# A change to a kernel

A Trainium2 kernel in Tile. Each change is traced through the code before it is run; then its result is given, and at the end why.

## The inputs

From the reference program:

~~~python
D_MODEL = 1024
BATCH = 1
SEQ = 1024
DEPTH = 1
CHUNK = 64
MIX_WIDTH = D_MODEL
CONV_WIDTH = MIX_WIDTH // 2
CONV_KSIZE = 31
RW_WIDTH = MIX_WIDTH - CONV_WIDTH
RW_HEAD_DIM = 64
RW_HEADS = RW_WIDTH // RW_HEAD_DIM
LORA_W = 64
LORA_A = 64
LORA_G = 128
RW_PROJ = 3 * RW_WIDTH + LORA_W + LORA_A + LORA_G
IN_PROJ = 2 * CONV_WIDTH + RW_PROJ
PEER_HEADS = 8
PEER_NKEYS = 128
PEER_TOPK = 16
PEER_QDIM = 256
PEER_N_EXPERTS = PEER_NKEYS * PEER_NKEYS
PEER_TOKEN_BLOCK = 128
ALPHA = (2.0 * DEPTH) ** 0.25
BETA = (8.0 * DEPTH) ** -0.25
LN_EPS = 1e-5
GN_EPS = 64e-5
kernel_name = "hybrid_conv_rwkv7_peer_deepnorm_adaln"
~~~

The reference program's inputs, by name, type and shape:

~~~text
x: float32 [1, 1024, 1024]
c: float32 [1, 1024]
cond_w: float32 [1024, 6144]
cond_b: float32 [6144]
w_in: float32 [1024, 2816]
mu_shift: float32 [1792]
conv_w: float32 [31, 512]
conv_b: float32 [512]
conv_ln_g: float32 [512]
conv_ln_b: float32 [512]
rw_w0: float32 [512]
rw_w2: float32 [64, 512]
rw_a0: float32 [512]
rw_a2: float32 [64, 512]
rw_g2: float32 [128, 512]
rw_kk: float32 [512]
rw_ka: float32 [512]
rw_rk: float32 [8, 64]
rw_lnx_g: float32 [512]
rw_lnx_b: float32 [512]
w_out: float32 [1024, 1024]
ln1_g: float32 [1024]
ln1_b: float32 [1024]
peer_wq: float32 [1024, 2048]
peer_k1: float32 [8, 128, 128]
peer_k2: float32 [8, 128, 128]
peer_u: float32 [16384, 1024]
peer_v: float32 [16384, 1024]
ln2_g: float32 [1024]
ln2_b: float32 [1024]
~~~

## The kernel

This version passes the check below. Parts that the changes do not touch are left out, as marked.

~~~python
import math
from contextlib import ExitStack, nullcontext
import numpy as np
import concourse.bass as bass
import concourse.tile as tile
from concourse import mybir
from concourse._compat import with_exitstack
F32 = mybir.dt.float32
F32R = mybir.dt.float32r
BF = mybir.dt.bfloat16
I32 = mybir.dt.int32
U32 = mybir.dt.uint32
AF = mybir.ActivationFunctionType
OP = mybir.AluOpType
AX = mybir.AxisListType
PSUM = bass.MemoryType.PSUM
DRAM = bass.MemoryType.DRAM
S = 1024
D = 1024
KD = 8
CW = 512
KS = 31
NH = 8
TOPK = 16
NK = 128
ALPHA = 2.0 ** 0.25
LN_EPS = 1e-5
GN_EPS = 64e-5
CEXP = math.exp(-0.5)
HALF = 512
GT = 5, 6, 7
DT = [t for t in range(8) if t not in GT]
ND = 128 * len(DT)
NW = ND // 2 if ND > 512 else ND
PB = 256
REGIONS = [(0, 2, 16), (2, 2, 8), (4, 4, 4), (8, 8, 1)]
NCAND = sum(m * w for _, m, w in REGIONS)
TB = 32
GBUF = 6
AHEAD = 4
NMM = 3
PSG, PSD = 3, 3
SLOW = 4
GSTEP = 12
NTMP = 28
WRAW = 2
WSPLIT = 3
RUN = 4
HP = 'wq', 10
GPRI = 500
P2C = 1
NP2 = 12
PIN = 3
STEPS = 4, 3
RATES = 1.0, 1.0
NPAGE = 31
TSLOW = 2
TGATE = 12
CBUF = 4
GB = 3
ABUF = 6
VBUF = 4
COLS = [("cond_b", 48), ("mu", 14), ("conv_w", 4 * KS), ("conv_b", 4), ("cln_g", 4), ("cln_b", 4),
        ("w0", 4), ("a0", 4), ("kk", 4), ("ka", 4), ("rk", 4), ("gn_g", 4), ("gn_b", 4)]
COFF = {}
_o = 0
# ... lines 67 to 69 left out
NCOLS = _o
@with_exitstack
def layer_kernel(ctx, tc, x, cols, c_row, cond_w, w_in, w2a2, g2, w_out, ln_rows, wq, keys, peer_u, peer_ut, peer_v, peer_vt, out):
    nc = tc.nc
    V, A, G, T = nc.vector, nc.scalar, nc.gpsimd, nc.tensor
    ld = nc.sync.dma_start
    const = ctx.enter_context(tc.tile_pool(name="const", bufs=1))
    small = ctx.enter_context(tc.tile_pool(name="small", bufs=4))
    dram = ctx.enter_context(tc.tile_pool(name="dram", bufs=1, space=DRAM))
    colt = const.tile([128, NCOLS], F32)
    ld(colt, cols)
    def col(n, i=None):
        a, b = COFF[n]
        return colt[:, a:b] if i is None else colt[:, a + i:a + i + 1]
    ident = const.tile([128, 128], F32)
    iota = const.tile([128, 128], F32)
    G.iota(iota, pattern=[[1, 128]], base=0, channel_multiplier=0, allow_small_or_imprecise_dtypes=True)
    eps_ln = const.tile([128, 1], F32)
    V.memset(eps_ln, LN_EPS)
    eps_gn = const.tile([128, 1], F32)
    V.memset(eps_gn, GN_EPS)
    mod = const.tile([128, 48], F32)
    modp = const.tile([128, 8, 2], F32)
    wc = [const.tile([128, 4, 8], F32, name=f"wc{h}") for h in range(2)]
    last = const.tile([128, 14], F32)
    mod_d = dram.tile([6, 8, 128], F32, name="mod_d")
    dt = lambda shape, name, n: [dram.tile(shape, F32, name=f"{name}{i}") for i in range(n)]
# ... lines 97 to 105 left out
    h2t_d = dram.tile([2, KD, 128, ND], F32, name="h2t_d")
    sel_d = dt([3, 128, 128], "sel_d", 8)
    score_d = {t: [dram.tile([128, 512], F32, name=f"score_d{t}_{g}") for g in range(4)] for t in range(6, 8)}
    split_d, fetched = {}, {}
    GPART = [(0, ND // TB - 4), (ND // TB - 4, ND // TB - 1), (ND // TB - 1, ND // TB)]
    G_d = [dram.tile([32, 128, b - a, 4 * TB], F32, name=f"G_d{a}") for a, b in GPART]
    fex = ctx.enter_context(ExitStack())
    psum = fex.enter_context(tc.tile_pool(name="psum", bufs=NMM, space=PSUM))
    ws = fex.enter_context(tc.tile_pool(name="ws", bufs=2))
    pgp = fex.enter_context(tc.tile_pool(name="pgp", bufs=NPAGE))
    fet = fex.enter_context(ExitStack())
    fe = fet.enter_context(tc.tile_pool(name="fe", bufs=1))
    ji = fe.tile([128, 128], I32)
    G.iota(ji, pattern=[[1, 128]], base=0, channel_multiplier=-1)
    jf = fe.tile([128, 128], F32)
    V.tensor_copy(jf, ji)
    V.tensor_scalar(ident, jf, 0.0, None, op0=OP.is_equal)
    ones_h = fe.tile([128, 128], F32)
    V.memset(ones_h, 0.0)
    V.memset(ones_h[0:64, 0:64], 1.0)
    V.memset(ones_h[64:128, 64:128], 1.0)
    ones_m = fe.tile([128, 128], F32)
    V.memset(ones_m, 1.0 / CW)
    iota_q = const.tile([128, TOPK, TOPK], BF, name="iota_q")
    V.tensor_copy(iota_q, iota[:, :TOPK, None].to_broadcast([128, TOPK, TOPK]))
    def mm(w=512):
        return psum.tile([128, 512], F32, tag="mm", name="mm")[:, :w]
    def mgate():
        return (psg[0] if psg else psum).tile([128, 512], F32, tag="mgate", name="mgate", bufs=PSG if psg else 1)
    def page(name, dt=F32, w=512):
        return pgp.tile([128, max(w, 512)], dt, tag="pg", name=name)[:, :w]
    def load_raw(src):
        raw = fe.tile([128, KD, 128], F32, name="wraw", bufs=WRAW)
        ld(raw, src)
        return raw
    def load_split(src, j):
        both = ws.tile([128, 2, KD, 128], F32R, name="wsplit", bufs=WSPLIT)
        hi, lo = both[:, 0], both[:, 1]
        key = src.tensor.name, j
        if key in split_d:
            fetched[key] = ld(both.bitcast(F32), split_d[key])
        else:
            raw = load_raw(src[j])
            A.activation(hi, raw, AF.Copy)
            G.tensor_sub(lo, raw, hi.bitcast(F32))
            split_d[key] = dram.tile([128, 2, KD, 128], F32, name=f"split_{key[0]}{j}")
            ld(split_d[key], both.bitcast(F32))
        return hi, lo
    def proj(w, act, pt):
        whi, wlo = w
        ahi, alo = act
        i = 0
        for k in range(KD):
            for l, r in ((whi, ahi), (whi, alo), (wlo, ahi)):
                T.matmul(pt, l[:, k, :], r[k], start=i == 0, stop=i == 3 * KD - 1)
                i += 1
                yield
    def stats(parts):
        st = small.tile([128, 2, 6], F32, name="bnst")
        for i in range(2):
            V.bn_stats(st[:, i, :], parts[i])
        mv = small.tile([128, 2], F32, name="bnmv")
        V.bn_aggr(mv, st)
        rs = small.tile([128, 1], F32, name="rstd")
        nr = small.tile([128, 1], F32, name="rnew")
        A.activation(rs, mv[:, 1:2], AF.Sqrt, bias=eps_ln)
        V.reciprocal(rs, rs)
        V.tensor_mul(nr, rs, rs)
        V.tensor_scalar(mv[:, 1:2], mv[:, 1:2], LN_EPS, -0.5, op0=OP.add, op1=OP.mult)
        V.tensor_scalar(nr, nr, mv[:, 1:2], 1.5, op0=OP.mult, op1=OP.add)
        V.tensor_mul(rs, rs, nr)
        return mv[:, 0:1], rs
    def normalize(dst, src):
        m, r = stats(src)
        b = small.tile([128, 1], F32, name="nbias")
        V.scalar_tensor_tensor(b, m, -1.0, r, op0=OP.mult, op1=OP.mult)
        for d_, s_ in zip(dst, src):
            A.activation(d_, s_, AF.Identity, bias=b, scale=r)
    def to_channels(xn, shift, scale, hi, lo, keep=None, ks=range(KD), bank=None):
        n = 128 * len(xn)
        for k in ks:
            pt = (bank or mm)()[:, :n]
            for i, parts in enumerate(xn):
                T.transpose(pt[:, 128 * i:128 * i + 128], parts[k // 4][:, 128 * (k % 4):128 * (k % 4) + 128], ident)
            hf = page("hf", w=n)
            A.activation(hf, pt, AF.Identity, bias=shift(k), scale=scale(k))
            A.activation(hi[k], hf, AF.Copy)
            V.tensor_sub(lo[k], hf, hi[k].bitcast(F32))
            if keep:
                keep(k, hi[k], lo[k])
    def step(jobs):
        while jobs:
            try:
                next(jobs[0])
                return
            except StopIteration:
                jobs.pop(0)
    def drain(gen):
        for _ in gen:
            pass
    silc = fe.tile([128, D], F32)
    ld(silc, c_row.to_broadcast([128, D]))
    sc = fe.tile([128, D], F32)
    A.activation(sc, silc, AF.Sigmoid)
    V.tensor_mul(silc, sc, silc)
    def cond_some(js, pool=fe):
        for j in js:
            w = pool.tile([128, D], F32, tag="wraw", name="cw", bufs=WRAW if pool is fe else CBUF)
            ld(w, cond_w[j])
            with behind(0) if PIN & 2 else nullcontext():
                V.scalar_tensor_tensor(w, w, 1.0, silc, op0=OP.mult, op1=OP.mult, accum_out=mod[:, j:j + 1])
        cs = slice(js[0], js[-1] + 1, js[1] - js[0])
        V.tensor_add(mod[:, cs], mod[:, cs], col("cond_b")[:, cs])
    w2a2_t = fe.tile([128, 512], F32)
    g2_t = fe.tile([128, 512], F32)
    mask0 = fe.tile([128, HALF], F32)
    V.memset(mask0, 1.0)
    V.memset(mask0.rearrange("p (c t) -> p c t", t=64)[:, :, 0:1], 0.0)
    ubuf = [fe.tile([128, 4, KS - 1 + HALF], F32, name="u", bufs=1) for _ in range(1)][0]
    utail = fe.tile([128, 4, KS - 1], F32)
    G.memset(utail, 0.0)
    V.memset(last, 0.0)
    nmu = const.tile([128, 14], F32)
    V.tensor_scalar(nmu, col("mu"), -1.0, 1.0, op0=OP.mult, op1=OP.add)
    def load_x(t, pg_):
        parts = [pg_("xt") for _ in range(2)]
        for i in range(2):
            ld(parts[i], x[128 * t:128 * t + 128, 512 * i:512 * i + 512])
        return parts
    def inproj(h, ps, pg_):
        def m2():
            return ps.tile([128, 512], F32, name="m2") if h == 0 else mgate()
        def tp(name):
            return pg_.tile([128, 512], F32, tag="pg", name=name)
        tok = slice(HALF * h, HALF * h + HALF)
        xn = []
        hi = [page("hhi", F32R) for _ in range(KD)]
        lo = [page("hlo", F32R) for _ in range(KD)]
        shift, scale = lambda k: mod[:, k:k + 1], lambda k: modp[:, k, 0:1]
# ... lines 245 to 261 left out
        else:
            for g in range(2):
                xn = []
                for i in range(2):
                    parts = load_x(4 * h + 2 * g + i, tp)
                    normalize(parts, parts)
                    xn.append(parts)
                sl = slice(256 * g, 256 * g + 256)
                to_channels(xn, shift, scale, [t[:, sl] for t in hi], [t[:, sl] for t in lo])
                yield
        def tile_of(j):
            w = load_split(w_in, j)
            pt = mm()
            yield from proj(w, (hi, lo), pt)
            return pt
        def shifted(j):
            pt = yield from tile_of(j)
            p = fe.tile([128, 1 + HALF], F32, name="pshift", bufs=2)
            A.activation(p[:, 0:1], last[:, j - 8:j - 7], AF.Copy)
            A.activation(p[:, 1:], pt, AF.Copy)
            A.activation(last[:, j - 8:j - 7], p[:, HALF:], AF.Copy)
            d = tp("xm")
            A.activation(d, pt, AF.Copy, scale=nmu[:, j - 8:j - 7])
            V.scalar_tensor_tensor(d, p[:, :HALF], col("mu", j - 8), d, op0=OP.mult, op1=OP.add)
            return d
        def glu():
            while conv_left:
                slow_step(1)
            for ct in range(4):
                if first and ct == 0:
                    pa, pg = first
                else:
                    pa = yield from tile_of(ct)
                    pg = yield from tile_of(4 + ct)
                s_ = tp("gsig")
                A.activation(s_, pg, AF.Sigmoid)
                A.activation(ubuf[:, ct, :KS - 1], utail[:, ct, :], AF.Copy)
                V.tensor_mul(ubuf[:, ct, KS - 1:], pa, s_)
                A.activation(utail[:, ct, :], ubuf[:, ct, HALF:], AF.Copy)
                if h == 1:
                    cond_some(range(32 + 4 * ct, 36 + 4 * ct))
            slow.append(conv(h))
            conv_left.append(h)
        if h == 0:
            yield from glu()
        lw = tp("lw")
        xl = yield from shifted(20)
        A.activation(lw[0:64], xl[0:64], AF.Tanh)
        A.activation(lw[64:128], xl[64:128], AF.Copy)
        sg = tp("sg")
        xg = yield from shifted(21)
        A.activation(sg, xg, AF.Sigmoid)
        def products(ct):
            cs = slice(128 * ct, 128 * ct + 128)
            r = yield from shifted(8 + ct)
            k_ = yield from shifted(12 + ct)
            v = yield from shifted(16 + ct)
            if h == 1:
                cond_some(range(16 + 4 * ct, 20 + 4 * ct))
# ... lines 321 to 335 left out
        def mixed(ct, r, k_, v, sig, a):
# ... lines 337 to 345 left out
            W = tp("W")
# ... lines 347 to 355 left out
            V.scalar_tensor_tensor(kkn, k_, col("kk", ct), nr, op0=OP.mult, op1=OP.mult)
            km = sq
            V.tensor_scalar(km, a, 1.0, col("ka", ct), op0=OP.subtract, op1=OP.mult)
            V.scalar_tensor_tensor(km, km, 1.0, k_, op0=OP.add, op1=OP.mult)
            ch = lambda ap: ap.rearrange("p (c t) -> p c t", t=64)
            G.tensor_mul(a, a, kkn)
            V.tensor_mul(a, a, iW)
# ... lines 363 to 370 left out
            T.matmul(pb, ones_h, km, start=True, stop=True)
            ready[h] = V.tensor_mul(km, pb, v)
            G.tensor_mul(r, r, W)
            ld(AR_d[h][ct, :, :, 1, :], ch(r))
            ld(bv_d[h][ct], km)
            yield
        before = None
        for ct in range(4):
            now = yield from products(ct)
            if before:
                yield from mixed(*before)
            before = now
        yield from mixed(*before)
        if h == 1:
            yield from glu()
            V.tensor_scalar_add(modp[:, :, 1], mod[:, 32:40], 1.0)
            pt = mm(128)
            T.transpose(pt[:48], mod, ident)
            mrow = page("mrow", w=128)
            A.activation(mrow[:48], pt[:48], AF.Copy)
            ld(mod_d.rearrange("a b p -> (a b) p"), mrow[:48])
    slow, gates, gb, conv_left, psg, selbank = [], [], [], [], [], [None]
    ready = {}
    def behind(h):
        return tc.issue_after(ready[h].ins) if h in ready else nullcontext()
    PE_TAPS = 13
    def conv(h):
        acc = []
        for ct in range(4):
            wk = lambda k: colt[:, COFF["conv_w"][0] + KS * ct + k:COFF["conv_w"][0] + KS * ct + k + 1]
            win = lambda k: ubuf[:, ct, k:k + HALF]
            a, pt = page("cacc"), mm()
            acc.append(a)
            with behind(0) if PIN & 1 else nullcontext():
                V.tensor_scalar(a, win(0), wk(0), col("conv_b", ct), op0=OP.mult, op1=OP.add)
            i, j = 1, KS - PE_TAPS
            while i < KS - PE_TAPS or j < KS:
                for _ in range(3):
                    if i < KS - PE_TAPS:
                        V.scalar_tensor_tensor(a, win(i), wk(i), a, op0=OP.mult, op1=OP.add)
                        i += 1
                if j < KS:
                    n = min(2, KS - j)
                    dg = page("ctap").rearrange("p (k c) -> p k c", k=4)
                    for k in range(n):
                        A.activation(dg[:, k, :], ident, AF.Copy, scale=wk(j + k))
                    for k in range(n):
                        T.matmul(pt, dg[:, k, :], win(j + k), start=j + k == KS - PE_TAPS, stop=j + k == KS - 1)
                    j += n
                yield
            V.tensor_add(a, a, pt)
        pmn = mm()
        for ct in range(4):
            T.matmul(pmn, ones_m, acc[ct], start=ct == 0, stop=ct == 3)
        for ct in range(4):
            V.tensor_sub(acc[ct], acc[ct], pmn)
        yield
        pv = mm()
        for ct in range(4):
            s2 = page("s2")
            A.activation(s2, acc[ct], AF.Square)
            T.matmul(pv, ones_m, s2, start=ct == 0, stop=ct == 3)
        rs = page("crs")
        A.activation(rs, pv, AF.Sqrt, bias=eps_ln)
        V.reciprocal(rs, rs)
        yield
        for ct in range(4):
            y = acc[ct]
            V.tensor_mul(y, y, rs)
            A.activation(y, y, AF.Identity, bias=col("cln_b", ct), scale=col("cln_g", ct))
            sc_ = page("csig")
            A.activation(sc_, y, AF.Sigmoid)
            G.tensor_mul(y, y, sc_)
            ld(conv_d[h][ct], y)
            yield
        conv_left.remove(h)
    def slow_step(n):
        for _ in range(n):
            while slow:
                try:
                    next(slow[0])
                    break
                except StopIteration:
                    slow.pop(0)
    with (tc.tile_pool(name="tps", bufs=4, space=PSUM, side="right") as tps,
          tc.tile_pool(name="tpg", bufs=NTMP, side="right") as tpg):
        drain(inproj(0, tps, tpg))
    rwx = ctx.enter_context(ExitStack())
    psr = rwx.enter_context(tc.tile_pool(name="psr", bufs=1, space=PSUM, side="right"))
    rw = rwx.enter_context(tc.tile_pool(name="rw", bufs=2, side="right"))
    rc = rw
    bank = [psr.tile([128, 512], F32, name=f"bank{i}", bufs=1) for i in range(7 - NMM)]
    turn = [0, 0, 0]
    def mr(s):
        turn[s] += 1
        i = turn[s] % 2
        return bank[s][:, 256 * i:256 * i + 256].rearrange("p (a b) -> p a b", b=64)
    def mE(s):
        return bank[3 + s % (4 - NMM)].rearrange("p (a b) -> p a b", a=4)
    lo_, hi_ = slice(0, 64), slice(64, 128)
    dd = rc.tile([128, 64], F32, name="dd", bufs=1)
    V.tensor_copy(dd[lo_], jf[lo_, 0:64])
    V.tensor_copy(dd[hi_], jf[hi_, 64:128])
    maskA = rc.tile([128, 2, 64], F32, name="maskA", bufs=1)
# ... lines 475 to 477 left out
    eye64 = rc.tile([128, 64], F32, name="eye64", bufs=1)
    V.tensor_scalar(eye64, dd, 0.0, None, op0=OP.is_equal)
    pi = page("pi", I32, 64)
    G.iota(pi, pattern=[[0, 64]], base=0, channel_multiplier=1)
    V.tensor_scalar(pi, pi, 63, None, op0=OP.bitwise_and)
    qi = page("qi", I32, 64)
    G.iota(qi, pattern=[[1, 64]], base=0, channel_multiplier=0)
# ... lines 485 to 488 left out
    for l in range(6):
        a_, b_ = (qi, pi) if l == 0 else (pi, qi)
        V.tensor_scalar(ia, a_, l, None, op0=OP.logical_shift_right)
        V.tensor_scalar(ib, b_, l, None, op0=OP.logical_shift_right)
        V.tensor_tensor(ib, ia, ib, op=OP.subtract)
        V.tensor_scalar(ia, ia, 1, None, op0=OP.bitwise_and)
        nm = rc.tile([128, 64], F32, name=f"offm{l}", bufs=1)
        V.tensor_copy(nm, ia)
        V.tensor_copy(fa, ib)
        V.tensor_scalar(fa, fa, 1.0, None, op0=OP.is_equal)
        V.tensor_mul(nm, nm, fa)
        offm.append(nm)
    state = [rw.tile([128, 4, 64], F32, name="SN", bufs=2)]
    V.memset(state[0], 0.0)
    b4 = lambda m: m[:, None, :].to_broadcast([128, 4, 64])
    side, rate, credit, fills = [], [0.0], [0.0], [0]
    def fill():
        credit[0] += rate[0]
        fills[0] += 1
        if credit[0] >= RUN:
            credit[0] -= RUN
            for _ in range(RUN):
                step(side)
        if fills[0] % SLOW == 0:
            slow_step(1)
        if gb and fills[0] % GSTEP == 0:
            step(gates)
    def pairs(n, fn):
        for q in range(n):
            fn(lo_, q)
            fn(hi_, q)
            fill()
    kept, ys, late, normed, page2, st3, blocks = {}, {}, [], {}, [], [], [0]
    def quad(name, bufs=3):
        return rw.tile([128, 4, 64], F32, name=name, bufs=bufs)
    def solve(c):
        h, cc = c // 8, c % 8
        ar = rw.tile([128, 4, 2, 64], F32, name="arl", bufs=4)
        ld(ar.rearrange("p g a t -> p g (a t)"), AR_d[h][:, :, cc].rearrange("g p a t -> p g (a t)"))
        bk = rw.tile([128, 4, 3, 64], F32, name="bkl", bufs=2)
# ... lines 529 to 531 left out
        EM = rw.tile([128, 4, 128], F32, name="EM", bufs=3)
        OM = rw.tile([128, 4, 128], F32, name="OM", bufs=3)
        AT = quad("AT", 2)
# ... lines 535 to 542 left out
        MT = quad("MT")
# ... lines 544 to 555 left out
        M = quad("M", 2)
        V.transpose(flat(M), flat(MT))
        yield
        Q = quad("Q")
        BKe, BKo = quad("BKe"), quad("BKo")
        for l in range(1, 6):
# ... lines 562 to 564 left out
            if l < 5:
                pT = cmp_()
                pairs(4, lambda h, p: T.matmul(pT[h, p], AT[h, p, :], half_(M, 0)[h, p], start=True, stop=True))
                t1 = rw.tile([128, 4, 32], F32, name="T1", bufs=2).rearrange("p q (n b) -> p q n b", b=b)
# ... lines 569 to 590 left out
            if l < 5:
# ... lines 592 to 594 left out
                MT = quad("MT")
# ... lines 596 to 602 left out
    def pass_state(c):
        ar, EM, OM, MT, Q, UVe, UVo, BKe, BKo = kept.pop(c)
        ST = state[0]
# ... lines 606 to 619 left out
        SN = rw.tile([128, 4, 64], F32, name="SN", bufs=2)
# ... lines 621 to 630 left out
        if c % 2 == 0:
            ys[0] = rw.tile([128, 2, 4, 64], F32, name="yt", bufs=1)
# ... lines 633 to 636 left out
    def group_norm(j, y):
        h, ts = j // 4, slice(128 * (j % 4), 128 * (j % 4) + 128)
        bt = rw.tile([128, 4, 128], F32, name="bvl", bufs=1)
        ld(bt, bv_d[h][:, :, ts].rearrange("g p t -> p g t"))
        gg = rw.tile([128, 4, 128], F32, name="gl", bufs=1)
        ld(gg, gt_d[h][:, :, ts].rearrange("g p t -> p g t"))
        s1 = small.tile([128, 2, 4], F32, name="gs1")
        V.tensor_reduce(s1, y, axis=AX.X, op=OP.add)
        V.tensor_scalar(s1, s1, 1.0 / 64, None, op0=OP.mult)
        V.tensor_sub(y, y, s1[:, :, :, None].to_broadcast([128, 2, 4, 64]))
        y2 = rw.tile([128, 2, 4, 64], F32, tag="yo", name="yt2", bufs=1)
        A.activation(y2, y, AF.Square)
        s2 = small.tile([128, 2, 4], F32, name="gs2")
        V.tensor_reduce(s2, y2, axis=AX.X, op=OP.add)
        s3 = small.tile([128, 2, 4], F32, name="gs3")
        s4 = small.tile([128, 2, 4], F32, name="gs4")
        A.activation(s3, s2, AF.Sqrt, bias=eps_gn, scale=1.0 / 64)
# ... lines 654 to 661 left out
        yo = rw.tile([128, 4, 128], F32, tag="yo", name="yo", bufs=1)
        for i in range(2):
            pt = mr(2)
            pairs(4, lambda h, p: T.matmul(pt[h, p, :], y[h, i, p, :], eye64[h], start=True, stop=True))
            for p in range(4):
                A.activation(yo[:, p, 64 * i:64 * i + 64], pt[:, p, :], AF.Identity, bias=col("gn_b", p),
                             scale=col("gn_g", p))
        V.tensor_add(yo, yo, bt)
        G.tensor_mul(yo, yo, gg)
        ld(rwkv_d[j].rearrange("g p t -> p g t"), yo)
    def duo(name, dt=F32, pg_=page):
        ps = [pg_(name, dt).rearrange("p (a t) -> p a t", a=2) for _ in range(KD // 2)]
        return ps, [ps[k // 2][:, k % 2, :] for k in range(KD)]
    def best16(vs, ix, sm):
        V.max(vs[:, 0:8], sm)
        V.max_index(ix[:, 0:8], vs[:, 0:8], sm)
        V.match_replace(sm, vs[:, 0:8], sm, -3.0e38)
        V.max(vs[:, 8:16], sm)
        V.max_index(ix[:, 8:16], vs[:, 8:16], sm)
    def front(t0, pg_):
        n, nt, tile0 = PB, PB // 128, t0 // 128
        fetch = [tile0 + t in GT for t in range(nt)]
        hp, hi = duo("ychi", F32R, pg_)
        lp, lo = duo("yclo", F32R, pg_)
        for i in range(KD // 2):
            f = pg_("ycf").rearrange("p (a t) -> p a t", a=2)
            if i < 2:
                c = t0 % HALF
                ld(f, conv_d[t0 // HALF][2 * i:2 * i + 2, :, c:c + n].rearrange("g p t -> p g t"))
            else:
                for t in range(nt):
                    ld(f[:, :, 128 * t:128 * t + 128],
                       rwkv_d[tile0 + t][2 * i - 4:2 * i - 2].rearrange("g p t -> p g t"))
            A.activation(hp[i], f, AF.Copy)
            G.tensor_sub(lp[i], f, hp[i].bitcast(F32))
        yield
        y1 = duo("y1", F32, pg_)[1]
        for j in range(KD):
            w = load_split(w_out, j)
            pt = mm(n)
            yield from proj(w, (hi, lo), pt)
            A.activation(y1[j], pt, AF.Copy, scale=mod[:, 16 + j:17 + j])
        rows = {}
        for nm, src in (("g1", ln_rows[0]), ("b1", ln_rows[1])) + (
                (("sh2", mod_d[3]), ("sc2", mod_d[4])) if any(fetch) else ()):
            rows[nm] = [pg_("row_" + nm) for _ in range(2)]
            s_ = src.rearrange("a b -> (a b)") if len(src.shape) == 2 else src
            for i in range(2):
                ld(rows[nm][i], s_[512 * i:512 * i + 512][None, :].to_broadcast([128, 512]))
        xn = []
        for t in range(nt):
            xt = load_x(tile0 + t, pg_)
            for i in range(2):
                pt = mm()
                for k in range(4):
                    T.transpose(pt[:, 128 * k:128 * k + 128], y1[4 * i + k][:, 128 * t:128 * t + 128], ident)
                V.scalar_tensor_tensor(xt[i], xt[i], ALPHA, pt, op0=OP.mult, op1=OP.add)
            normalize(xt, xt)
            for i in range(2):
                V.tensor_mul(xt[i], xt[i], rows["g1"][i])
                G.tensor_add(xt[i], xt[i], rows["b1"][i])
                ld(x1_d[tile0 + t][:, 512 * i:512 * i + 512], xt[i])
            xs = [pg_("xn2") for _ in range(2)]
            normalize(xs, xt)
            if fetch[t]:
                for i in range(2):
                    V.scalar_tensor_tensor(xt[i], rows["sc2"][i], 1.0, xs[i], op0=OP.add, op1=OP.mult)
                    G.tensor_add(xt[i], xt[i], rows["sh2"][i])
                    ld(h2_d[tile0 + t][:, 512 * i:512 * i + 512], xt[i])
            xn.append(xs)
            yield
        normed[t0] = xn
    def query(t0):
        n, nt, tile0 = PB, PB // 128, t0 // 128
        fetch = [tile0 + t in GT for t in range(nt)]
        xn = normed.pop(t0)
        hi, lo = duo("h2hi", F32R)[1], duo("h2lo", F32R)[1]
        def keep(k, h, l):
            for w, f in enumerate((h, l)):
                for t in range(nt):
                    if not fetch[t]:
                        d = 128 * DT.index(tile0 + t)
                        ld(h2t_d[w, k, :, d:d + 128], f[:, 128 * t:128 * t + 128].bitcast(F32))
        to_channels(xn, lambda k: mod[:, 24 + k:25 + k], lambda k: modp[:, k, 1:2], hi, lo, keep)
        yield
        vi = [page("vi").rearrange("p (q h a r) -> p q h a r", q=2, h=NH, a=2) for t in range(nt)
              if tile0 + t not in score_d]
        val = [t[:, 0] for t in vi]
        idx = [t[:, 1].bitcast(U32) for t in vi]
        for g in range(4):
            kt = pgp.tile([128, 4, 128], F32, tag="pg", name="keys")
            ld(kt, keys[:, 4 * g:4 * g + 4, :])
            qt = []
            for m in range(4):
                w = load_split(wq, 4 * g + m)
                pt = mm(n)
                yield from proj(w, (hi, lo), pt)
                if m % 2 == 0:
                    qp = page("qt").rearrange("p (a t) -> p a t", a=2)
                A.activation(qp[:, m % 2, :], pt, AF.Copy)
                qt.append(qp[:, m % 2, :])
            for t in range(nt):
                ps = mm()
                for m in range(4):
                    T.matmul(ps[:, 128 * m:128 * m + 128], qt[m][:, 128 * t:128 * t + 128], kt[:, m, :],
                             start=True, stop=True)
                s = page("s12")
                A.activation(s, ps, AF.Copy)
                if tile0 + t in score_d:
                    ld(score_d[tile0 + t][g], s)
                    yield
                    continue
                for m in range(4):
                    best16(val[t][:, 2 * g + m // 2, m % 2], idx[t][:, 2 * g + m // 2, m % 2], s[:, 128 * m:128 * m + 128])
                    yield
        for t in range(len(vi)):
            slow.append(choose(tile0 + t, val[t], idx[t], 0, NH, 4, lambda nm, d, w, p=page2[0] if t0 == S - 2 * PB and P2C else page: p(nm, d, w), G))
    def choose_late(tt, lt):
        for g in range(4):
            s = lt.tile([128, 512], F32, name="lscore")
            ld(s, score_d[tt][g])
            vi = lt.tile([128, 128], F32, name="lvi").rearrange("p (q h a r) -> p q h a r", q=2, h=2, a=2)
            val, idx = vi[:, 0], vi[:, 1].bitcast(U32)
            for m in range(4):
                best16(val[:, m // 2, m % 2], idx[:, m // 2, m % 2], s[:, 128 * m:128 * m + 128])
                yield
            yield from choose(tt, val, idx, 2 * g, 2, 2, lambda nm, d, w: lt.tile([128, w], d, name="l" + nm), V)
    def choose(tt, val, idx, h0, nh, nb, new, E):
        n = nh * TOPK
        sh3 = [128, nh, TOPK]
        quad = lambda nm, dt=F32: new(nm, dt, 4 * n).rearrange("p (q h r) -> p q h r", q=4, h=nh)
        qf, qg, qu = quad("tkf"), quad("tkg"), quad("tku", U32)
        m1, m2, m3 = (qf[:, i] for i in range(3))
# ... lines 795 to 797 left out
        for hh in range(0, nh, nb):
            hs = slice(hh, hh + nb)
            cand = new("cand", F32, nb * NCAND).rearrange("p (h c) -> p h c", h=nb)
            o = 0
            for i, m, w in REGIONS:
                V.tensor_add(cand[:, :, o:o + m * w].rearrange("p h (a b) -> p h a b", b=w),
                             val[:, hs, 0, i:i + m][:, :, :, None].to_broadcast([128, nb, m, w]),
                             val[:, hs, 1, 0:w][:, :, None, :].to_broadcast([128, nb, m, w]))
                o += m * w
            for h in range(hh, hh + nb):
# ... lines 808 to 810 left out
        V.tensor_scalar(m1, place, 32.0, None, op0=OP.is_ge)
        V.tensor_scalar(m2, place, 48.0, None, op0=OP.is_ge)
        V.tensor_scalar(m3, place, 64.0, None, op0=OP.is_ge)
        yield
        V.tensor_add(shf, m1, m2)
        V.scalar_tensor_tensor(shf, m3, 2.0, shf, op0=OP.mult, op1=OP.add)
        V.tensor_scalar(shi, shf, -1.0, 4.0, op0=OP.mult, op1=OP.add)
        yield
        V.tensor_tensor(qi_, pos.bitcast(I32), shi, op=OP.logical_shift_right)
        V.tensor_tensor(ri_, qi_, shi, op=OP.logical_shift_left)
        V.scalar_tensor_tensor(m1, m2, 3.0, m1, op0=OP.mult, op1=OP.add)
        V.scalar_tensor_tensor(m1, m3, 24.0, m1, op0=OP.mult, op1=OP.add)
# ... lines 823 to 826 left out
        V.scalar_tensor_tensor(jsel, place, 1.0, ri_, op0=OP.mult, op1=OP.subtract)
# ... lines 828 to 849 left out
        mx = small.tile([128, NH], F32, name="mx")[:, :nh]
# ... lines 851 to 853 left out
        sm = small.tile([128, NH], F32, name="sm")[:, :nh]
        V.tensor_reduce(sm, top, axis=AX.X, op=OP.add)
# ... lines 856 to 861 left out
    def gate_matrix(tt, chosen):
        three = lambda nm: gb[0].tile([128, 3, 128], F32, name=nm)
        quad_ = lambda nm: gb[0].tile([128, 4, 128], F32, name=nm, bufs=GB)
# ... lines 865 to 873 left out
        pt = (selbank[0].tile([128, 512], F32, tag="mgate", name="selbank", bufs=1) if selbank[0] else mgate())[:, :384]
        pt = pt.rearrange("p (w t) -> p w t", w=3)
# ... lines 876 to 882 left out
        A.activation(neg, pt, AF.Copy, scale=-1.0)
        for r0 in range(0, 128, TB):
            blocks[0] += 1
            if st3 and tt != DT[-1] and blocks[0] % 3 == 0:
                stage = st3[0].tile([128, 128, TB], F32, name="stage3")
            else:
                stage = gb[0].tile([128, 128, TB], F32, name="stage", bufs=2)
            for q in range(0, TB, 4):
                ts = slice(r0 + q, r0 + q + 4)
                oa, ob = quad_("oa"), quad_("ob")
                V.tensor_tensor(oa, iota[:, None, :].to_broadcast([128, 4, 128]),
                                i1[:, ts, None].to_broadcast([128, 4, 128]), op=OP.is_equal)
                pt = mgate().rearrange("p (t e) -> p t e", t=4)
                V.tensor_tensor(ob[:, :3], iota[:, None, :].to_broadcast([128, 3, 128]),
                                i2[:, ts.start:ts.start + 3, None].to_broadcast([128, 3, 128]), op=OP.is_equal)
                G.tensor_mul(ob[:, :3], ob[:, :3], gt[:, ts.start:ts.start + 3, None].to_broadcast([128, 3, 128]))
                c, o = slice(ts.start + 3, ts.start + 4), ob[:, 3, :]
                A.activation(o, iota, AF.Square, bias=neg[:, 1, c])
                A.activation(o, o, AF.Relu, bias=gt[:, c], scale=neg[:, 2, c])
                for t in range(4):
                    T.matmul(pt[:, t, :], ob[:, t, :], oa[:, t, :], start=True, stop=True)
# ... lines 904 to 914 left out
    drain(solve(0))
    flight, firsts = [[solve(1)]], []
    for c in range(16):
        if c == 5:
            while side and side[0] is first:
                step(side)
        if c == 9:
            while conv_left:
                slow_step(1)
            while side and side[0] in firsts[:2]:
                step(side)
            fet.close()
            gb.append(fex.enter_context(tc.tile_pool(name="gb", bufs=1)))
        if c < 14:
            flight.append([solve(c + 2)])
        for _ in pass_state(c):
            for i, f in enumerate(flight):
                for _ in range(STEPS[i]):
                    step(f)
            step(late)
        if flight:
            f = flight.pop(0)
            while f:
                step(f)
        if c % 4 == 3 and c < 15:
            while late:
                step(late)
            side.append(front(64 * (c - 3), page))
            firsts.append(side[-1])
            if c < 11:
                side.append(query(64 * (c - 3)))
                firsts.append(side[-1])
            rate[0] = RATES[1]
    while late:
        step(late)
    rwx.close()
    psg.append(ctx.enter_context(tc.tile_pool(name="psg", bufs=PSG, space=PSUM, side="right")))
    de = ctx.enter_context(tc.tile_pool(name="de", bufs=1, side="right"))
    gfirst = de.tile([128, 128], F32, name="gz").rearrange("p (e t) -> p e t", e=4)
    selx = ctx.enter_context(ExitStack())
    selbank[:] = [selx.enter_context(tc.tile_pool(name="pss", bufs=1, space=PSUM, side="right")), psum]
    pg2x = ExitStack()
    st3.append(pg2x.enter_context(tc.tile_pool(name="st3", bufs=1, side="right")))
    pg2 = pg2x.enter_context(tc.tile_pool(name="pg2", bufs=NP2, side="right"))
    page2.append(lambda name, dt=F32, w=512: pg2.tile([128, max(w, 512)], dt, tag="pg2", name=name)[:, :w])
    side += [front(S - PB, page2[0]), query(S - 2 * PB), query(S - PB)]
    while side or slow or gates:
        step(side)
        fills[0] += 1
        if fills[0] % TSLOW == 0 or not side:
            slow_step(1)
        if fills[0] % TGATE == 0 or not side:
            with tc.high_priority(offset=GPRI) if GPRI else nullcontext():
                step(gates)
    pg2x.close()
    dp = ctx.enter_context(tc.tile_pool(name="dp", bufs=1, side="right"))
    h2h, h2l = ([dp.tile([128, ND], F32R, name=f"h2{w}{k}") for k in range(KD)] for w in "hl")
    with tc.issue_after(fetched[HP].ins) if HP else nullcontext():
        for k in range(KD):
            for w, h in enumerate((h2h, h2l)):
                ld(h[k].bitcast(F32), h2t_d[w, k])
    selx.close()
    fex.close()
    dl = ctx.enter_context(tc.tile_pool(name="dl", bufs=1))
    dg = ctx.enter_context(tc.tile_pool(name="dg", bufs=1))
    df = ctx.enter_context(tc.tile_pool(name="df", bufs=1))
    dy = ctx.enter_context(tc.tile_pool(name="dy", bufs=1))
    gp = ctx.enter_context(tc.tile_pool(name="gp", bufs=1, side="right"))
    lt = ctx.enter_context(tc.tile_pool(name="lt", bufs=1, side="right"))
    psd = ctx.enter_context(tc.tile_pool(name="psd", bufs=PSD, space=PSUM))
    psy = ctx.enter_context(tc.tile_pool(name="psy", bufs=1, space=PSUM))
    def mg(w=512):
        return psg[0].tile([128, 512], F32, tag="mgate", name="mg", bufs=PSG)[:, :w]
    def md(w=512):
        return psd.tile([128, 512], F32, tag="md", name="md")[:, :w]
    def grow(dt=F32):
        return gp.tile([128, D], dt, name="grow", bufs=GBUF)
    def bcast_row(src):
        r = grow()
        ld(r, src[None, :].to_broadcast([128, D]))
        return r
    def residual_norm(t, acc):
        xt = grow()
        ld(xt, x1_d[t])
# ... lines 999 to 1009 left out
    def gather(t):
# ... lines 1011 to 1013 left out
        for w in range(3):
            s = gp.tile([128, 128], F32, name=f"gsel{w}")
            ld(s, sel_d[t][w])
            sel.append(s)
        eid = gp.tile([128, 128], I32, name="eid", bufs=2)
        V.scalar_tensor_tensor(eid, sel[0], 128.0, sel[1], op0=OP.mult, op1=OP.add)
        hs = grow()
        ld(hs, h2_d[t])
        ht = psy.tile([128, D], F32, tag="ghy", name="gh")
        A.activation(ht, hs, AF.Copy)
        z = de.tile([128, 128], F32, name="gz")
        yield
        pend = []
        for k in range(256 + AHEAD):
# ... lines 1028 to 1038 left out
            elif i == 128:
                A.activation(z, z, AF.Gelu)
                V.tensor_mul(z, z, sel[2])
                y = psy.tile([128, D], F32, tag="ghy", name="gy")
# ... lines 1043 to 1053 left out
    def gather_to(frac):
        while side and done[0] < frac * n_side:
            step(side)
            done[0] += 1
    NBLK = [slice(a_, a_ + NW) for a_ in range(0, ND, NW)]
    NT = ND // 128
    y_acc = dy.tile([128, NT, D], F32, name="yacc")
    def split_w(pool, name, src, shape, bufs):
        raw = de.tile(shape, F32, tag="raw", name=name + "raw", bufs=3)
        ld(raw, src)
        hi = pool.tile(shape, F32R, name=name + "hi", bufs=bufs)
        A.activation(hi, raw, AF.Copy)
        lo = pool.tile(shape, F32R, name=name + "lo", bufs=bufs)
        G.tensor_sub(lo, raw, hi.bitcast(F32))
        return hi, lo
    def load_u(e):
        return split_w(de, "u", peer_ut[e], [128, KD, 128], 2)
    def load_v(g, c):
        return split_w(df, "v", peer_vt[g, c], [128, 2, 512], VBUF)
    def load_g(g):
        t = dg.tile([128, ND // TB, 4, TB], F32, name="gmat", bufs=2)
        for (a, b), src in zip(GPART, G_d):
            if g or b < ND // TB:
                ld(t[:, a:b].rearrange("p b e t -> p b (e t)"), src[g])
            else:
                A.activation(t[:, a], gfirst, AF.Copy)
        return t
    u_next = load_u(0)
    g_next = load_g(0)
    for g in range(32):
# ... lines 1084 to 1087 left out
        for e in range(4):
# ... lines 1089 to 1093 left out
            ah, al = (dl.tile([128, ND], F32R, name=n_, bufs=ABUF) for n_ in ("ah", "al"))
# ... lines 1095 to 1108 left out
        if g == 31:
            xts = []
            for t in range(NT):
                xts.append(de.tile([128, D], F32, tag="raw" if t < 2 else "uhi" if t < 4 else "ulo", name="xres",
                                   bufs=3 if t < 2 else 2))
                ld(xts[t], x1_d[DT[t]])
            rows = [dg.tile([128, ND // TB, 4, TB], F32, name="gmat", bufs=2).rearrange("p b e t -> p (b e t)")
# ... lines 1116 to 1119 left out
        for half in range(2):
# ... lines 1121 to 1123 left out
            for t in range(NT):
# ... lines 1125 to 1136 left out
                else:
                    ins = V.tensor_add(ya, p, ya)
                    if late:
                        with tc.issue_after(ins.ins):
                            t_ = min(late)
                            if next(late[t_], late) is late:
                                late.pop(t_)
                gather_to((g + 0.5 + (NT * half + t) / (4 * NT)) / 31)
                if g == 31 and half == 1:
                    xt = xts[t]
                    V.tensor_mul(y_acc[:, t], y_acc[:, t], lnr[2])
                    V.scalar_tensor_tensor(xt, xt, ALPHA, y_acc[:, t], op0=OP.mult, op1=OP.add)
                    halves = [xt[:, 0:512], xt[:, 512:1024]]
                    normalize(halves, halves)
                    V.tensor_mul(xt, xt, lnr[0])
                    V.tensor_add(xt, xt, lnr[1])
                    ld(out[128 * DT[t]:128 * DT[t] + 128], xt)
    gather_to(2)
def layout(i):
    a = {k: np.asarray(v) for k, v in i.items()}
    cw = lambda v: np.ascontiguousarray(v.reshape(-1, 128).T)
    cols = np.concatenate([
        cw(a["cond_b"]), cw(a["mu_shift"]),
        a["conv_w"].reshape(KS, 4, 128).transpose(2, 1, 0).reshape(128, 4 * KS),
        cw(a["conv_b"]), cw(a["conv_ln_g"]), cw(a["conv_ln_b"]), cw(a["rw_w0"]), cw(a["rw_a0"]), cw(a["rw_kk"]),
        cw(a["rw_ka"]), cw(a["rw_rk"].reshape(-1)), cw(a["rw_lnx_g"]), cw(a["rw_lnx_b"])], axis=1)
    def tiles(w, n):
        k, m = w.shape
        return np.ascontiguousarray(w.reshape(k // 128, 128, m // n, n).transpose(2, 1, 0, 3))
    keys = np.stack([a["peer_k1"], a["peer_k2"]], axis=1).reshape(16, NK, 128).transpose(2, 0, 1)
    vt = a["peer_v"].reshape(32, 2, 2, 128, 2, 512).transpose(0, 4, 1, 3, 2, 5).reshape(32, 4, 128, 2, 512)
    ut = a["peer_u"].reshape(128, 128, KD, 128).transpose(0, 3, 2, 1)
    return {
        "x": a["x"].reshape(S, D), "cols": cols, "c_row": a["c"].reshape(1, D),
        "cond_w": np.ascontiguousarray(a["cond_w"].T).reshape(48, 128, D), "w_in": tiles(a["w_in"], 128),
        "w2a2": np.concatenate([a["rw_w2"], a["rw_a2"]], axis=0), "g2": a["rw_g2"], "w_out": tiles(a["w_out"], 128),
        "ln_rows": np.stack([a["ln1_g"], a["ln1_b"], a["ln2_g"], a["ln2_b"]]), "wq": tiles(a["peer_wq"], 128),
        "keys": np.ascontiguousarray(keys), "peer_u": a["peer_u"], "peer_ut": np.ascontiguousarray(ut),
        "peer_v": a["peer_v"], "peer_vt": np.ascontiguousarray(vt),
    }
NAMES = ["x", "cols", "c_row", "cond_w", "w_in", "w2a2", "g2", "w_out", "ln_rows", "wq", "keys", "peer_u", "peer_ut", "peer_v",
         "peer_vt"]
def kernel(**inputs):
    import concourse.bacc as bacc
    from concourse.bass_utils import run_bass_kernel_spmd
    nc = bacc.Bacc("TRN2", target_bir_lowering=False, num_devices=1)
    arrays = {k: np.ascontiguousarray(v) for k, v in layout(inputs).items()}
    args = [nc.dram_tensor(k, arrays[k].shape, mybir.dt.from_np(arrays[k].dtype), kind="ExternalInput").ap()
            for k in NAMES]
    out = nc.dram_tensor("out", (S, D), F32, kind="ExternalOutput").ap()
    with tile.TileContext(nc, schedule_with_timeline_sim=True) as tc:
        layer_kernel(tc, *args, out)
    r = run_bass_kernel_spmd(nc, [arrays], core_ids=[0])
    return r.results[0]["out"].reshape(1, S, D)
~~~

## The check

Each version is built for the chip and then run in the instruction-level simulator with its race detector on. The run must end, and the outputs must be finite and agree with the reference within bounds. A version can fail by a data race, a semaphore race, a deadlock, NaN or inf, wrong values, a read of memory that it has not written, or a refusal by the build. The simulator fills memory that was never written with NaN and refuses most reads of bytes that still belong to an earlier tile. Tile gives a tile its slot at its first write; tiles of one tag take their slots in the order in which the code first writes them, while other ready work may be reordered; a deadlock over slots is found when the kernel is built. The race detector takes semaphore waits and drains, with what follows from them, as order. Queue order serves between TensorE's matmuls and transposes, except in the row-tile case below; on another engine it does not order a compute instruction's write after an earlier compute instruction's read, whatever the distance. It also counts as data races, when nothing orders them, two engines on one PSUM bank and 32-partition quadrant, reads included; two matmuls from different row tiles of one tiling mode into one bank and quadrant; and two Pool instructions in which different Q7 cores both read or both write the same 16 partitions, the cores being counted from each operand's start partition. A wait on an engine's compute instruction covers its earlier compute instructions. Most reads of SBUF or PSUM bytes last written under another tensor's name are refused, padding included.

## Change 1, to the kernel above

~~~diff
--- before.py
+++ after.py
@@ -50,6 +50,8 @@
 GPRI = 500
 P2C = 1
 NP2 = 12
+LV = 512
+CD = 1
 PIN = 3
 STEPS = 4, 3
 RATES = 1.0, 1.0
@@ -138,7 +140,7 @@
         raw = fe.tile([128, KD, 128], F32, name="wraw", bufs=WRAW)
         ld(raw, src)
         return raw
-    def load_split(src, j):
+    def load_split(src, j, scale=None):
         both = ws.tile([128, 2, KD, 128], F32R, name="wsplit", bufs=WSPLIT)
         hi, lo = both[:, 0], both[:, 1]
         key = src.tensor.name, j
@@ -146,6 +148,9 @@
             fetched[key] = ld(both.bitcast(F32), split_d[key])
         else:
             raw = load_raw(src[j])
+            if scale is not None:
+                r_ = raw.rearrange("p (k a) b -> p k (a b)", k=2)
+                V.tensor_mul(r_, r_, scale[:, None, :].to_broadcast([128, 2, 512]))
             A.activation(hi, raw, AF.Copy)
             G.tensor_sub(lo, raw, hi.bitcast(F32))
             split_d[key] = dram.tile([128, 2, KD, 128], F32, name=f"split_{key[0]}{j}")
@@ -200,6 +205,9 @@
                 return
             except StopIteration:
                 jobs.pop(0)
+    def run(jobs):
+        for j in jobs:
+            yield from j
     def drain(gen):
         for _ in gen:
             pass
@@ -300,7 +308,7 @@
                 A.activation(utail[:, ct, :], ubuf[:, ct, HALF:], AF.Copy)
                 if h == 1:
                     cond_some(range(32 + 4 * ct, 36 + 4 * ct))
-            slow.append(conv(h))
+            (held if CD and h == 1 else slow).append(conv(h))
             conv_left.append(h)
         if h == 0:
             yield from glu()
@@ -390,7 +398,7 @@
             A.activation(mrow[:48], pt[:48], AF.Copy)
             ld(mod_d.rearrange("a b p -> (a b) p"), mrow[:48])
     slow, gates, gb, conv_left, psg, selbank = [], [], [], [], [], [None]
-    ready = {}
+    ready, held = {}, []
     def behind(h):
         return tc.issue_after(ready[h].ins) if h in ready else nullcontext()
     PE_TAPS = 13
@@ -695,12 +703,11 @@
             A.activation(hp[i], f, AF.Copy)
             G.tensor_sub(lp[i], f, hp[i].bitcast(F32))
         yield
-        y1 = duo("y1", F32, pg_)[1]
-        for j in range(KD):
-            w = load_split(w_out, j)
-            pt = mm(n)
-            yield from proj(w, (hi, lo), pt)
-            A.activation(y1[j], pt, AF.Copy, scale=mod[:, 16 + j:17 + j])
+        gate = [None, None]
+        if (w_out.tensor.name, 0) not in split_d:
+            gate = [pg_("row_gate") for _ in range(2)]
+            for i in range(2):
+                ld(gate[i], mod_d[2].rearrange("a b -> (a b)")[512 * i:512 * i + 512][None, :].to_broadcast([128, 512]))
         rows = {}
         for nm, src in (("g1", ln_rows[0]), ("b1", ln_rows[1])) + (
                 (("sh2", mod_d[3]), ("sc2", mod_d[4])) if any(fetch) else ()):
@@ -708,28 +715,45 @@
             s_ = src.rearrange("a b -> (a b)") if len(src.shape) == 2 else src
             for i in range(2):
                 ld(rows[nm][i], s_[512 * i:512 * i + 512][None, :].to_broadcast([128, 512]))
-        xn = []
-        for t in range(nt):
-            xt = load_x(tile0 + t, pg_)
-            for i in range(2):
-                pt = mm()
-                for k in range(4):
-                    T.transpose(pt[:, 128 * k:128 * k + 128], y1[4 * i + k][:, 128 * t:128 * t + 128], ident)
-                V.scalar_tensor_tensor(xt[i], xt[i], ALPHA, pt, op0=OP.mult, op1=OP.add)
+        xts = [load_x(tile0 + t, pg_) for t in range(nt)]
+        for i in range(2):
+            acc = [mm() for _ in range(nt)]
+            for kk in range(KD // 2):
+                wide = [w.rearrange("p (k a) b -> p k (a b)", k=2) for w in load_split(w_out, 4 * i + kk, gate[i])]
+                for k2 in range(2):
+                    k = 2 * kk + k2
+                    whi, wlo = (w[:, k2] for w in wide)
+                    for t in range(nt):
+                        ts = slice(128 * t, 128 * t + 128)
+                        for q, (l, r) in enumerate(((hi, whi), (lo, whi), (hi, wlo))):
+                            T.matmul(acc[t], l[k][:, ts], r, start=k == 0 and q == 0, stop=k == KD - 1 and q == 2)
+                            yield
+                            yield
+            for t, xt in enumerate(xts):
+                V.scalar_tensor_tensor(xt[i], xt[i], ALPHA, acc[t], op0=OP.mult, op1=OP.add)
+        yield
+        for xt in xts:
             normalize(xt, xt)
+        yield
+        for t, xt in enumerate(xts):
             for i in range(2):
                 V.tensor_mul(xt[i], xt[i], rows["g1"][i])
                 G.tensor_add(xt[i], xt[i], rows["b1"][i])
+        yield
+        xn = [[pg_("xn2") for _ in range(2)] for _ in range(nt)]
+        for xs, xt in zip(xn, xts):
+            normalize(xs, xt)
+        for t, xt in enumerate(xts):
+            for i in range(2):
                 ld(x1_d[tile0 + t][:, 512 * i:512 * i + 512], xt[i])
-            xs = [pg_("xn2") for _ in range(2)]
-            normalize(xs, xt)
+        yield
+        for t in range(nt):
             if fetch[t]:
+                xt, xs = xts[t], xn[t]
                 for i in range(2):
                     V.scalar_tensor_tensor(xt[i], rows["sc2"][i], 1.0, xs[i], op0=OP.add, op1=OP.mult)
                     G.tensor_add(xt[i], xt[i], rows["sh2"][i])
                     ld(h2_d[tile0 + t][:, 512 * i:512 * i + 512], xt[i])
-            xn.append(xs)
-            yield
         normed[t0] = xn
     def query(t0):
         n, nt, tile0 = PB, PB // 128, t0 // 128
@@ -775,7 +799,7 @@
                     best16(val[t][:, 2 * g + m // 2, m % 2], idx[t][:, 2 * g + m // 2, m % 2], s[:, 128 * m:128 * m + 128])
                     yield
         for t in range(len(vi)):
-            slow.append(choose(tile0 + t, val[t], idx[t], 0, NH, 4, lambda nm, d, w, p=page2[0] if t0 == S - 2 * PB and P2C else page: p(nm, d, w), G))
+            slow.append(choose(tile0 + t, val[t], idx[t], 0, NH, 4, lambda nm, d, w, p=page2[0] if t0 == S - 2 * PB and P2C else page: p(nm, d, w), V if t0 >= LV else G))
     def choose_late(tt, lt):
         for g in range(4):
             s = lt.tile([128, 512], F32, name="lscore")
@@ -919,9 +943,9 @@
             while side and side[0] is first:
                 step(side)
         if c == 9:
-            while conv_left:
+            while conv_left and slow:
                 slow_step(1)
-            while side and side[0] in firsts[:2]:
+            while side and side[0] in firsts[:2 + CD]:
                 step(side)
             fet.close()
             gb.append(fex.enter_context(tc.tile_pool(name="gb", bufs=1)))
@@ -941,6 +965,9 @@
                 step(late)
             side.append(front(64 * (c - 3), page))
             firsts.append(side[-1])
+            if c == 3 and CD:
+                side.append(run(held))
+                firsts.append(side[-1])
             if c < 11:
                 side.append(query(64 * (c - 3)))
                 firsts.append(side[-1])
@@ -1169,7 +1196,8 @@
     return {
         "x": a["x"].reshape(S, D), "cols": cols, "c_row": a["c"].reshape(1, D),
         "cond_w": np.ascontiguousarray(a["cond_w"].T).reshape(48, 128, D), "w_in": tiles(a["w_in"], 128),
-        "w2a2": np.concatenate([a["rw_w2"], a["rw_a2"]], axis=0), "g2": a["rw_g2"], "w_out": tiles(a["w_out"], 128),
+        "w2a2": np.concatenate([a["rw_w2"], a["rw_a2"]], axis=0), "g2": a["rw_g2"], "w_out": np.ascontiguousarray(
+            a["w_out"].reshape(4, 2, 128, 2, 512).transpose(3, 0, 2, 1, 4).reshape(8, 128, 8, 128)),
         "ln_rows": np.stack([a["ln1_g"], a["ln1_b"], a["ln2_g"], a["ln2_b"]]), "wq": tiles(a["peer_wq"], 128),
         "keys": np.ascontiguousarray(keys), "peer_u": a["peer_u"], "peer_ut": np.ascontiguousarray(ut),
         "peer_v": a["peer_v"], "peer_vt": np.ascontiguousarray(vt),
~~~

### Trace

1. Hunks in order.
 - Constants `LV = 512` and `CD = 1` are added; `NP2 = 12` stays.
 - `load_split` gains `scale`, a VectorE multiply on `raw` (tag `wraw`) before the split.
 - `run(jobs)` chains generators.
 - `glu` for h = 1 puts `conv(1)` into `held`, not `slow`; `held` is defined beside `ready`.
 - `front` loses the `y1` pages, the `proj` call and the transposes. It gains `row_gate` pages, loads the rows before the matmuls, loads both tiles' `xt` first, and accumulates token-major in `acc` (two `mm` banks per half).
 - `choose` gets V for `t0 >= LV`.
 - The c == 9 loops, the c == 3 push and the `w_out` layout change.

2. Does the layout agree with the indexing? `reshape(4, 2, 128, 2, 512).transpose(3, 0, 2, 1, 4)` gives (i, kk, p, k2, b), so index 4i+kk, partition p, flat k2·512+b holds w_out[(2kk+k2)·128+p, 512i+b]. The device view `"p (k a) b -> p k (a b)", k=2` gives [128, 2, 512], and `w[:, k2]` is [128, 512]. With `l[k][:, ts]` of [128, 128] the product is [tokens, 512 channels], one full bank. First trip j = 0, k = 0; last trip j = 7, k = 7 with `stop` at q = 2. Indices and shapes agree.

3. Is the gate correct and written? It used to be `mod[:, 16 + j:17 + j]`, channel 128j+p. `mod_d[2]` is rows 16 to 23, flat 128j+p, and slice 512i matches column 512i+b. `ld(mod_d.rearrange(...), mrow[:48])` runs at the end of `inproj(1)`, which the c == 5 loop drains. `front(0)` stores scaled splits under all eight keys, so later fronts fetch them with `gate = [None, None]`. The multiply is SBUF in place, fp32, partition 0 on both inputs, legal for VectorE. No fault in values here.

4. Is `conv(1)` done before `fet.close()` takes `ubuf` and `ones_m`? At c = 3 `side` receives front(0), run(held), query(0), so `firsts[:3]` holds exactly these. The c == 9 loop `while side and side[0] in firsts[:2 + CD]` steps them to the end. `held` is filled in `glu` of `inproj(1)`, ahead in `side`. `while conv_left and slow` cannot spin once `slow` is empty. `conv_d[1]` is stored before front(512) is stepped. All closed by that `firsts[:2 + CD]` loop.

5. Two `mm` accumulators are open in separate banks, each with `start` only at k = 0, q = 0. One group per bank, so no `first_mm` clears another's bits; the Trainium skill's PSUM page makes the zero region a whole bank, and each group owns one. With `NMM = 3`, half 0 uses two slots, half 1's `acc[0]` takes the third, and half 1's `acc[1]` needs one released by `V.scalar_tensor_tensor(xt[i], xt[i], ALPHA, acc[t], ...)`. That release needs `xt` loaded. This link matters in step 9.

6. Pages in `pgp` (31 slots). front(0): hp 4, lp 4, gate 2, rows 4, xts 4 make 18 at the matmuls; `xn` comes after hp, lp and gate are finished. conv(1) then holds 4 accumulators plus a few temporaries beside 4 `xn`. front(512), with tile 5 in GT, holds 8 + 8 + 4 = 20 beside whatever `choose` holds; `choose` is partly left out, so the exact sum cannot be formed. No overflow follows from printed lines.

7. The other page pool: `side += [front(S - PB, page2[0]), ...]` runs front(768) on `pg2`, with `bufs=NP2`, 12 slots, one tag. First the passing code is counted: hp 4 and lp 4 die with the last projection, y1 4 and rows 8 fill 12, and `xt` would be number 13. Does that contradict its passing? The transposes of `y1` need no `xt`: t = 0, i = 0, then t = 0, i = 1, then t = 1, i = 0 use the three `mm` banks. After the third, y1's first two pages have no reader left, which frees two slots for the first `xt` pair. The count of 12 is thus just sufficient.

8. The same walk after the change, t0 = 768, tile0 = 6, `fetch = [True, True]`. Each `ycf` page is released after its `hp` and `lp`. After four trips 8 slots are held by hp and lp. `gate` takes none, as the keys are in `split_d`. Then the row pages are first written in code order:
 - g1: 2 pages, total 10.
 - b1: 2 pages, total 12.
 - sh2[0]: the thirteenth page; it must wait.
 After it come sh2[1], sc2 (2) and `xts` (4), all of the same tag and all written later.

9. Can anything release a `pg2` slot before sh2[0]?
 - g1 and b1 are last read by `V.tensor_mul(xt[i], xt[i], rows["g1"][i])` and `G.tensor_add(xt[i], xt[i], rows["b1"][i])`, which need `xt`, written after sh2.
 - hp and lp are last read by the i = 1, t = 1 matmuls: `l[k][:, ts]` runs every k for both tiles and both halves.
 Could TensorE run ahead, as in step 7? Half 0 needs no `xt` and fills two banks, and half 1's `acc[0]` takes the third. Half 1's `acc[1]` needs a fourth. A bank from half 0 is free only after the STT on `xt[0]`, and `xt` stands behind sh2 and sc2 in the tag. So not one page of hp or lp is finished: even page 0 (k = 0, 1) is still needed by `acc[1]` of half 1. The escape that served `y1` does not exist here.

10. The cycle: sh2[0] waits for a `pg2` slot; every slot is held by hp, lp, g1 or b1; hp and lp wait for the last accumulator's bank; that bank waits for an STT on `xt`; `xt` waits behind sh2[0]. Nothing outside `front` uses `pg2` at this time: the `choose` jobs with `page2[0]` come from query(512), later in `side`. No left-out line enters the cycle.

11. Remaining: `choose` with V as `E` changes only what left-out lines do. In `normalize` the added neighbours pass through tiles whose dependencies Tile tracks. The removed `y1` took with it the waits around its own pages.

12. Weighing: layout, gating and convolution order hold. The slot cycle in `pg2` holds on every schedule with 12 slots and 3 `mm` banks, and is met while the kernel is built, ahead of any simulation. The forecast is a deadlock over the slots of tag `pg2` in front(768).

Verdict before the run: it deadlocks (chance of passing: 4 in 100).

### Result

The version deadlocked.

~~~text
DeadlockException: Deadlock detected!
Tile uhi_14074 (needed by I-14075, InstActivation from kernel.py::1092) is waiting for a slot of tag 'uhi' (without tag= or offset=, a tile's tag is its name) of pool 'de' (bufs=2); all of that tag's slots are held by uhi_13994, uhi_14008.
Tile uraw_14269 (needed by I-14270, InstDMACopy from kernel.py::1090) is waiting for a slot of tag 'raw' of pool 'de' (bufs=3); all of that tag's slots are held by uraw_14072, uraw_14182, vraw_14188.
Tile row_sh2_10740 (needed by I-10742, InstDMACopy from kernel.py::717) is waiting for a slot of tag 'pg2' of pool 'pg2' (bufs=12); all of that tag's slots are held by row_b1_10736, row_b1_10737, row_g1_10732, row_g1_10733, ychi_10706, ychi_10707, ychi_10708, ychi_10709, yclo_10710, yclo_10711, yclo_10712, yclo_10713.
Tile wsplit_11058 (needed by I-11059, InstDMACopy from kernel.py::148) is waiting for a slot of tag 'wsplit' (without tag= or offset=, a tile's tag is its name) of pool 'ws' (bufs=3); all of that tag's slots are held by wsplit_10924, wsplit_10978, wsplit_11018.
Tile mm_10923 (needed by I-10956, InstMatmult from kernel.py::729) is waiting for a slot of tag 'mm' (without tag= or offset=, a tile's tag is its name) of pool 'psum' (bufs=3); all of that tag's slots are held by mm_10756, mm_10757, mm_10922.
If the tiles on a line above must be live at the same time, raise bufs= for their tag or give some of them another tag.
  line 1215, in kernel: with tile.TileContext(nc, schedule_with_timeline_sim=True) as tc:
~~~

## Trying a fix

Steps 8 to 10 found this fault: row_sh2_10740 is the thirteenth page for the 12 slots of pg2, and mm_10923 waits behind mm_10756, mm_10757 and mm_10922. The matmuls need xts but not rows, so the row loads belong after them.

~~~diff
--- before.py
+++ after.py
@@ -709,11 +709,4 @@
             for i in range(2):
                 ld(gate[i], mod_d[2].rearrange("a b -> (a b)")[512 * i:512 * i + 512][None, :].to_broadcast([128, 512]))
-        rows = {}
-        for nm, src in (("g1", ln_rows[0]), ("b1", ln_rows[1])) + (
-                (("sh2", mod_d[3]), ("sc2", mod_d[4])) if any(fetch) else ()):
-            rows[nm] = [pg_("row_" + nm) for _ in range(2)]
-            s_ = src.rearrange("a b -> (a b)") if len(src.shape) == 2 else src
-            for i in range(2):
-                ld(rows[nm][i], s_[512 * i:512 * i + 512][None, :].to_broadcast([128, 512]))
         xts = [load_x(tile0 + t, pg_) for t in range(nt)]
         for i in range(2):
@@ -732,4 +725,11 @@
             for t, xt in enumerate(xts):
                 V.scalar_tensor_tensor(xt[i], xt[i], ALPHA, acc[t], op0=OP.mult, op1=OP.add)
+        rows = {}
+        for nm, src in (("g1", ln_rows[0]), ("b1", ln_rows[1])) + (
+                (("sh2", mod_d[3]), ("sc2", mod_d[4])) if any(fetch) else ()):
+            rows[nm] = [pg_("row_" + nm) for _ in range(2)]
+            s_ = src.rearrange("a b -> (a b)") if len(src.shape) == 2 else src
+            for i in range(2):
+                ld(rows[nm][i], s_[512 * i:512 * i + 512][None, :].to_broadcast([128, 512]))
         yield
         for xt in xts:
~~~

hp 4, lp 4 and xts 4 make exactly 12, so both halves can finish and return eight slots. The eight row pages take those. The four xn2 pages then need slots of g1 and b1, whose last readers need only xt, so they come free. No SBUF is added. The count has no slack, and a fault in the left-out lines of choose, now partly on VectorE, or later in the build may have been hidden; the chance stays high. Chance of passing: 85 in 100.

The patched version passed the check.

The run confirms that the order fits 12 slots of `pg2` and that no later fault stopped the check; the patched version was not run on a chip. The patch cures the fault and keeps the other hunks of the change. In front(768) the row loads now wait until the matmuls of the second half begin to release pages of hp and lp; in the earlier `front` calls they only come later in the code. The run does not prove any hunk alone, or that `choose` has slots to spare.

## Why change 1 failed

Tiles of one tag take slots in the order of their first writes, so a page that waits also holds back those written after it. A wait is safe only if some holder can be released without them. Before the change, the matmuls of `proj` and the first transposes of `y1` needed neither rows nor `xt`, and the row loads came after the projections, so holders could be released first.

On a chip. The build stops while the instructions are being ordered, so no program exists and nothing reaches a chip.

The trace in hindsight. The forecast was right, and by the cause in the message. Steps 8 to 10 decided it. Step 7's account of how the old order lived within 12 slots is hand reasoning about slot release; the passing kernel fits it but does not show it. Step 6 rested on left-out lines of `choose` and left its page sum open; the patched version moves the rows in the earlier `front` calls too, so it does not settle that sum, though the message has no line for tag `pg`. It keeps the other hunks of the change, so its pass bears out, for the check, the layout, gate and conv order of steps 2 to 4.

To carry over. When a block of tile writes is moved ahead of others that share a tag, recount the slots live at each first write in every pool the function is called with, and ask whether any holder can be released without a tile written later in that tag.
